# A change to a kernel

A Trainium2 kernel in Tile. Each change is traced through the code before it is run; then its result is given, and at the end why.

## The inputs

From the reference program:

~~~python
D_MODEL = 1024
BATCH = 1
SEQ = 512
DEPTH = 2
N_MIXERS = 2
BLOCK_Q = 128
EPS = 1e-6
FOX_HEADS = 16
FOX_HEAD_DIM = D_MODEL // FOX_HEADS
FOX_IN = 3 * D_MODEL + FOX_HEADS
FORGET_BIAS_INIT = 3.0
MLA_HEADS = 16
MLA_Q_RANK = 384
MLA_KV_RANK = 256
MLA_NOPE_DIM = 64
MLA_ROPE_DIM = 32
MLA_V_DIM = 64
MLA_QK_DIM = MLA_NOPE_DIM + MLA_ROPE_DIM
MLA_IN = MLA_Q_RANK + MLA_KV_RANK + MLA_ROPE_DIM
ROPE_THETA = 10000.0
N_GROUPS = 4
EXPERTS_PER_GROUP = 4
N_EXPERTS = N_GROUPS * EXPERTS_PER_GROUP
TOP_K_IN_GROUP = 2
D_EXPERT = 256
N_FOX_LAYERS = (DEPTH + 1) // 2
N_MLA_LAYERS = DEPTH // 2
kernel_name = "fox_mla_hier_moe_adaln_trunk"
~~~

The reference program's inputs, by name, type and shape:

~~~text
x: float32 [1, 512, 1024]
c: float32 [1, 1024]
positions: int32 [1, 512]
w_ada: float32 [2, 1024, 6144]
b_ada: float32 [2, 6144]
mix_norm: float32 [2, 1024]
ffn_norm: float32 [2, 1024]
fox_w_in: float32 [1, 1024, 3088]
fox_b_f: float32 [1, 16]
fox_q_norm: float32 [1, 64]
fox_k_norm: float32 [1, 64]
fox_w_out: float32 [1, 1024, 1024]
mla_w_in: float32 [1, 1024, 672]
mla_q_lat_norm: float32 [1, 384]
mla_kv_lat_norm: float32 [1, 256]
mla_w_uq: float32 [1, 384, 1536]
mla_w_ukv: float32 [1, 256, 2048]
mla_q_norm: float32 [1, 96]
mla_k_norm: float32 [1, 96]
mla_w_out: float32 [1, 1024, 1024]
moe_w_grp: float32 [2, 1024, 4]
moe_b_grp: float32 [2, 4]
moe_w_rt: float32 [2, 1024, 16]
moe_b_rt: float32 [2, 16]
moe_w_gate: float32 [2, 16, 1024, 256]
moe_w_up: float32 [2, 16, 1024, 256]
moe_w_down: float32 [2, 16, 256, 1024]
~~~

## The kernel

This version passes the check below. Parts that the changes do not touch are left out, as marked.

~~~python
import math
from contextlib import ExitStack
import numpy as np
import concourse.bass as bass
import concourse.tile as tile
from concourse import mybir
F32 = mybir.dt.float32
F32R = mybir.dt.float32r
BF16 = mybir.dt.bfloat16
I32 = mybir.dt.int32
AF = mybir.ActivationFunctionType
OP = mybir.AluOpType
# ... lines 13 to 15 left out
P = 128
D = 1024
S = 512
NT = S // P
KC = D // P
# ... lines 21 to 24 left out
N_EXP = 16
D_EXP = 256
CAP = 100
N_OVF = 10
FOX_LAG = 2
MLA_LAG = 4
QR, KVR, RD = 384, 256, 32
QKD = 96
THETA = 10000.0
XE, PLACE = 3, 4
MRAW2, MRAW3 = (2, 1), 2
NRAW, NSP = 8, 4
W0, W1, WE = ("fadg", "fadg"), ("ddgg", "ddgg"), "dddg"
GB = 16
NFIRST = 2
HPOOL = (1, 3)
# ... lines 41 to 46 stand in the diff
    def __init__(self, ctx, tc, io):
        self.ctx, self.tc, self.nc, self.io = ctx, tc, tc.nc, io
    def setup(self):
        ctx, tc, nc = self.ctx, self.tc, self.nc
        pool = lambda name, bufs=1, **k: ctx.enter_context(tc.tile_pool(name=name, bufs=bufs, **k))
        self.const = pool("const")
        self.small = pool("small", 2)
        self.wraw = pool("wraw", NRAW)
        self.wsp = pool("wsp", NSP)
        self.psum = pool("psum", 1, space=PSUM)
        self.dram = pool("dram", 1, space=DRAM)
        c = self.const
        jp = self.wraw.tile([P, P], I32, name="jp", tag="wraw")
        nc.gpsimd.iota(jp, pattern=[[1, P]], base=0, channel_multiplier=-1)
        self.ident = c.tile([P, P], F32, name="ident")
        nc.vector.tensor_scalar(self.ident, jp, 0.0, None, op0=OP.is_equal)
# ... lines 63 to 71 left out
        nc.vector.tensor_scalar(self.ranks[1], self.ranks[3], -2.0, 1.0, op0=OP.mult, op1=OP.add)
        nc.vector.memset(self.ranks[2], -1.0)
        self.prow = c.tile([P, 1], F32, name="prow")
        nc.gpsimd.iota(self.prow, pattern=[[0, 1]], base=0, channel_multiplier=1,
                       allow_small_or_imprecise_dtypes=True)
        self.first32 = c.tile([P, 1], F32, name="first32")
        nc.vector.tensor_reduce(self.first32, self.ident[:, 0:P:32], axis=AX.X, op=OP.add)
        self.eps = c.tile([P, 1], F32, name="eps")
        nc.vector.memset(self.eps, EPS)
    def ps(self, tag, shape=(P, 512)):
        bufs = {"mm": 2, "s": 2, "pt": 2, "pv": 1, "ad": 1}[tag]
        return self.psum.tile([P, 512], F32, name="ps_" + tag, tag=tag, bufs=bufs)
    def mm3(self, out, lhs, rhs, start, stop):
        mm = self.nc.tensor.matmul
        (lh, ll), (rh, rl) = lhs, rhs
        mm(out, lh, rh, start=start, stop=False)
        mm(out, lh, rl, start=False, stop=False)
        mm(out, ll, rh, start=False, stop=stop)
    def split(self, shape, src, name, eng=None, pool=None):
        hi, lo = (pool.tile(shape, F32R, name=name + a) if pool else
                  self.wsp.tile(shape, F32R, name=name + a, tag="w" + a) for a in "hl")
        self.nc.scalar.copy(hi, src)
        (eng or self.nc.vector).tensor_sub(lo, src, hi.bitcast(F32))
        return hi, lo
    def rsqrt(self, ssq, n, inv_n, name, add=None):
        nc, sm = self.nc, self.small
        y = sm.tile([P, n], F32, name="rsy" + name)
        nc.scalar.activation(y, ssq, AF.Ln, bias=self.eps if add is None else add, scale=inv_n)
        nc.scalar.activation(y, y, AF.Exp, scale=-0.5)
        v = sm.tile([P, n], F32, name="rsv" + name)
        nc.vector.tensor_scalar(v, ssq, inv_n, EPS if add is None else add, op0=OP.mult, op1=OP.add)
# ... lines 103 to 105 left out
        nc.vector.scalar_tensor_tensor(y, t, 1.5, y, op0=OP.add, op1=OP.mult)
# ... lines 107 to 111 left out
    def cond(self):
# ... lines 113 to 115 left out
        cs = c.tile([P, KC], F32, name="csil")
        nc.scalar.activation(cs, cc, AF.Silu)
        self.crep = c.tile([P, KC, 32], F32, name="crep")
        nc.vector.tensor_copy(self.crep, cs.unsqueeze(2).to_broadcast([P, KC, 32]))
    def ada_load(self, i, pair, k):
        out = []
        for u in range(2):
            w = self.wraw.tile([P, D], F32, name="wraw", tag="wraw")
            self.nc.sync.dma_start(w, _ap(self.io["w_ada"], i * D * 6 * D + k * P * 6 * D + (2 * pair + u) * D,
                                          [[6 * D, P], [1, D]]))
            out.append(w)
        return out
    def advance(self, work):
        while work:
            if next(work[0], self) is not self:
                return
            work.pop(0)
    def ada(self, i, pair, rows):
        nc, sm = self.nc, self.small
        bias, norm = (self.wraw.tile([P, 512], F32, name=f"ab{u}", tag="wraw") for u in range(2))
        nc.sync.dma_start(bias, _ap(self.io["b_ada"], i * 6 * D + pair * 2 * D, [[512, 4], [0, 32], [1, 512]]))
        if pair != 1:
            g0 = 64 if pair == 0 else 0
            src = self.io["mix_norm" if pair == 0 else "ffn_norm"]
            nc.sync.dma_start(norm[g0:g0 + 64], _ap(src, i * D, [[512, 2], [0, 32], [1, 512]]))
        p = self.ps("ad")
        nxt = self.ada_load(i, pair, 0)
        for k in range(KC):
            ws, nxt = nxt, self.ada_load(i, pair, k + 1) if k + 1 < KC else None
            for g in range(4):
                nc.tensor.matmul(p[32 * g:32 * g + 32, :], self.crep[:, k, :],
                                 ws[g // 2][:, (g % 2) * 512:(g % 2) * 512 + 512],
# ... lines 148 to 152 left out
        if pair != 1:
            r = out[g0:g0 + 64]
            nc.vector.scalar_tensor_tensor(r, r, 1.0, norm[g0:g0 + 64], op0=OP.add, op1=OP.mult)
        rows[i, pair] = self.dram.tile([4, 512], F32, name=f"arows{i}{pair}")
        nc.sync.dma_start(rows[i, pair], out[0:P:32, :])
    def ada_first(self, pool):
        nc = self.nc
        bias, norm = (pool.tile([P, 2, 256], F32, name=f"ab{u}") for u in range(2))
        for half in range(2):
            part = lambda name, u: _ap(self.io[name], u * D + half * 512, [[256, 2], [0, 32], [1, 256]])
# ... lines 163 to 166 left out
            for k in range(KC):
                w = self.wraw.tile([P, 2, 512], F32, name="wraw", tag="wraw")
                nc.sync.dma_start(w, _ap(self.io["w_ada"], k * P * 6 * D + half * 512, [[6 * D, P], [D, 2], [1, 512]]))
# ... lines 170 to 175 left out
            rows = pool.tile([P, 256], F32, name=f"arows{half}")
            nc.vector.tensor_add(rows, p, bias[:, half, :])
            r = rows[64:]
            nc.vector.scalar_tensor_tensor(r, r, 1.0, norm[64:, half, :], op0=OP.add, op1=OP.mult)
            t = self.ps("pt").rearrange("p (c r) -> p c r", c=4)[:, 0:2, :]
            for c in range(2):
                nc.tensor.transpose(t[:, c, :], rows[:, c * P:(c + 1) * P], self.ident)
# ... lines 183 to 185 left out
    def bcast(self, pool, rows, u, name):
        t = pool.tile([P, D], F32, name=name)
        self.nc.sync.dma_start(t[0:1, :], _ap(rows, u * D, [[0, 1], [1, D]]))
        self.nc.gpsimd.partition_broadcast(t, t[0:1, :])
        return t
    def rms(self, xt, junk, table=False):
        nc = self.nc
        ssq = self.small.tile([P, 1], F32, name="xss")
        sq = nc.scalar.activation(junk, xt, AF.Square, accum_out=ssq)
        with self.exp_ln(sq) if table else ExitStack():
            return self.rsqrt(ssq, 1, 1.0 / D, "x")
# ... lines 197 to 211 left out
    def first_rows(self, pool, x, hT, begin):
# ... lines 213 to 215 left out
        for t in range(NT):
            xt = x[t]
# ... lines 218 to 223 left out
        for half in range(2):
# ... lines 225 to 234 left out
            begun = next(begin)
# ... lines 236 to 240 left out
            pair = tuple(pool.tile([P, 13, P], F32R, name=f"pt{x}{b}") for x in "hl")
# ... lines 242 to 261 left out
    def prob_T(self, pr, i, PT):
# ... lines 263 to 266 left out
        sl = (slice(None), slice(i, 4 * i + 1, 3), slice(None))
# ... lines 268 to 330 left out
    def fox_begin(self, hT, pool):
        nc = self.nc
        mm = nc.tensor.matmul
        ps = [self.ps("mm" if t < 2 else "s") for t in range(NT)]
        f = self.ps("ad")
        ws, wfs = {}, None
        def rows(t, ks):
# ... lines 338 to 360 left out
    def fox_weights(self, pr, units=range(4)):
        W = 3 * D + H
        out = []
        for u in units:
            raw = self.wraw.tile([P, 2, 3, P], F32, name="wraw", tag="wraw")
# ... lines 366 to 368 left out
            hi, lo = self.split([P, 2, 384], raw.rearrange("p k a f -> p k (a f)"), "wq")
            out += [(hi[:, k, :], lo[:, k, :]) for k in range(2)]
        return out
    def fox_proj(self, ws, hT, t):
        ts = slice(t * P, t * P + P)
        p = self.ps("mm")
        for k in range(KC):
            self.mm3(p[:, :384], [x[:, k, ts] for x in hT], ws[k], k == 0, k == KC - 1)
        return p
    def fox_norm(self, p, t, qn, V2, pool):
# ... lines 379 to 383 left out
        nc.vector.tensor_reduce(ssq, sq, axis=AX.X, op=OP.add)
# ... lines 385 to 388 left out
        nc.scalar.copy(V2[:, t, :, 0:HD], pv)
        nc.vector.tensor_sub(V2[:, t, :, HD:], pv, V2[:, t, :, 0:HD].bitcast(F32))
    def fox_stack(self, qn, g2, pool, slots):
        nc = self.nc
        QS, KH = (slots.tile([P, 2, 512], F32R, name=n, tag=n, bufs=2) for n in ("QS", "KH"))
        KL = pool.tile([P, 512], F32R, name="KL", tag="KL", bufs=2)
        for u in range(2):
# ... lines 396 to 398 left out
            for e in range(2):
                a = slice(e * HD, (e + 1) * HD)
                b = slice((1 - e) * HD, (2 - e) * HD)
                hi = (QS if u == 0 else KH)[:, e, :]
                nc.scalar.activation(hi[a, :], p[a, :], AF.Copy, scale=g2[a, u:u + 1])
                lo = QS[b, e, :] if u == 0 else KL[a, :]
                nc.vector.scalar_tensor_tensor(lo, p[a, :], g2[a, u:u + 1], hi[a, :].bitcast(F32),
# ... lines 406 to 409 left out
    def fox(self, hT, begun, oT, pool, slots, fills):
# ... lines 411 to 413 left out
        def proj(pr, product):
            qn = slots.tile([P, NT, 256], F32, name="qn", tag="qn", bufs=1)
            V2 = slots.tile([P, NT, 2, 2 * HD], F32R, name="V2", tag="V2", bufs=3)
# ... lines 417 to 420 left out
            yield self.fox_stack(qn, self.foxg, pool, slots), V2
        def attend(pr, st, fill):
            (QS, KH, KL), V2 = st
            for e in range(2):
                h = 2 * pr + e
                a = slice(e * HD, (e + 1) * HD)
                negc = pool.tile([P, 512], F32, name="negc", tag="negc", bufs=1)
                nc.sync.dma_start(negc, _ap(cumd, h * S, [[0, P], [1, S]]))
# ... lines 429 to 441 left out
        ps, f, early = begun
        cumd = self.forget(f, pool)
        state = {0: [x for x in proj(0, ps.__getitem__)][-1]}
        def steps():
            for pr in range(H // 2):
                nxt = None
                if pr + 1 < H // 2:
                    ws = self.fox_weights(pr + 1) if pr else early
                    nxt = proj(pr + 1, lambda t, ws=ws: self.fox_proj(ws, hT, t))
                    next(nxt)
                def fill(n, nxt=nxt, pr=pr):
# ... lines 453 to 456 left out
                    if n % 2 and pr > 0:
                        self.advance(fills)
                yield from attend(pr, state.pop(pr), fill)
        self.pipeline(steps(), FOX_LAG)
    def rope_tables(self, pool):
# ... lines 462 to 477 left out
        nc.vector.tensor_scalar(k, ang, 1.0 / (2 * math.pi), magic, op0=OP.mult, op1=OP.add)
        nc.vector.tensor_single_scalar(k, k, -magic, op=OP.add)
# ... lines 480 to 482 left out
        for cc in (c1, c2, c3):
            nc.vector.scalar_tensor_tensor(ang, k, -cc, ang, op0=OP.mult, op1=OP.add)
# ... lines 485 to 490 left out
        nc.vector.tensor_scalar(cos, cos, -1.0, math.pi / 2, op0=OP.mult, op1=OP.add)
        self.last_sin = nc.scalar.activation(cos, cos, AF.Sin)
        return cos, sin
    def mla_prep(self, tables, pool, tmp):
# ... lines 495 to 498 left out
        for u, name in enumerate(("mla_q_norm", "mla_k_norm")):
            sc = -(QKD ** -0.5) if u == 0 else 1.0
            row = tmp.tile([P, RD], F32, name=f"mgr{u}")
            nc.sync.dma_start(row, _ap(io[name], HD, [[0, P], [1, RD]]))
            if u == 0:
                nc.vector.tensor_single_scalar(row, row, sc, op=OP.mult)
            col = pool.tile([QKD, 1], F32, name=f"mgc{u}")
            nc.vector.memset(col[HD:QKD, :], 1.0)
            nc.sync.dma_start(col[0:HD, :], _ap(io[name], 0, [[1, HD], [1, 1]]))
            if u == 0:
                nc.vector.tensor_single_scalar(col[0:HD, :], col[0:HD, :], sc, op=OP.mult)
            T = [pool.tile([P, NT, 2, half], F32, name=f"mt{u}{v}") for v in range(2)]
            gb = lambda a: row[:, a * half:(a + 1) * half].unsqueeze(1).to_broadcast([P, NT, half])
            nc.vector.tensor_mul(T[0][:, :, 0, :], cos, gb(0))
            nc.vector.tensor_mul(T[0][:, :, 1, :], cos, gb(1))
            nc.vector.scalar_tensor_tensor(T[1][:, :, 0, :], sin, -1.0, gb(1), op0=OP.mult, op1=OP.mult)
            nc.vector.tensor_mul(T[1][:, :, 1, :], sin, gb(0))
            out.append((T, col))
        return out
    def rope(self, pool, x, n, T, eng):
        half = RD // 2
        t = pool.tile([P, n, 2, half], F32, name="ropet", tag="ropet", bufs=1)
        eng.tensor_mul(t[:, :, 0, :], x[:, :, 1, :], T[1][:, :, 0, :])
# ... lines 522 to 528 stand in the diff
        shd = self.dram.tile([1, W], F32, name="shd")
        out = []
        for c0, n, per in ((0, QR, 2), (QR, KVR + RD, 3)):
            ps = self.ps("pv")
# ... lines 533 to 539 stand in the diff
                    nc.tensor.matmul(ps[g, :n], SH[:, k:k + 1].to_broadcast([P, 32]), raw[:, k - k0, :], start=(k < 4),
                                     stop=(k >= 4), tile_position=(0, k % 4 * 32), skip_group_check=True)
                raws.append((raw, k0, kn, n))
                if c0 == 0:
                    ws += self.gain_split(raws.pop(), G, self.wsp)
            r = self.small.tile([P, 512], F32, name="arows", bufs=1)
            nc.scalar.copy(r[:, :n], ps[:, :n])
            ps = self.ps("pv")
            nc.tensor.matmul(ps[0:1, :n], self.first32, r[:, :n], start=True, stop=True)
            nc.vector.tensor_copy(r[0:1, :n], ps[0:1, :n])
            nc.sync.dma_start(shd[:, c0:c0 + n], r[0:1, :n])
            out.append(ws or raws)
        return out, G, shd
    def gain_split(self, part, G, pool, **bufs):
        nc = self.nc
        raw, k0, kn, n = part
        hi, lo = (pool.tile([P, kn, n], F32R, name="wl" + a, tag="w" + a, **bufs) for a in "hl")
        for a in range(kn):
            g = G[:, k0 + a:k0 + a + 1]
            nc.scalar.activation(hi[:, a, :], raw[:, a, :], AF.Copy, scale=g)
# ... lines 560 to 566 stand in the diff
                    for n, r in (("cqT", QR), ("kvT", KVR)))
        kr = lat.tile([P, NT, RD], F32, name="kr")
        krs = lat.tile([P, NT], F32, name="krs")
# ... lines 570 to 578 stand in the diff
                nc.vector.tensor_sub(hT[1][sl], p, hT[0][sl].bitcast(F32))
            ri = lat.tile([P, 1], F32, name=f"xr{t}")
            junk = pool.tile([P, D], BF16, name="hj", tag="hj")
            nc.vector.tensor_copy(ri, self.rms(xt, junk, t == 0))
            rs.append(ri)
        for c0, n, dst, gname, rank in ((0, QR, cqT, "mla_q_lat_norm", QR),
                                        (QR, KVR + RD, kvT, "mla_kv_lat_norm", KVR)):
            gain = pool.tile([P, rank], F32, name="latg", tag="latg", bufs=2)
            nc.sync.dma_start(gain, _ap(io[gname], 0, [[0, P], [1, rank]]))
            shb = pool.tile([P, 384], F32, name="shb", tag="shb", bufs=2)
            nc.sync.dma_start(shb[:, :n], _ap(shd, c0, [[0, P], [1, n]]))
            ws = wq if c0 == 0 else [w for part in wkv for w in self.gain_split(part, G, pool, bufs=3)]
            for t in range(NT):
                ts = slice(t * P, t * P + P)
                p = self.ps("mm")
                for k in range(KC):
                    self.mm3(p[:, :n], [x[:, k, ts] for x in hT], ws[k], k == 0, k == KC - 1)
                pr = pool.tile([P, 384], F32, name="lpr", tag="lpr", bufs=2)
                nc.vector.scalar_tensor_tensor(pr[:, :n], p[:, :n], rs[t], shb[:, :n], op0=OP.mult, op1=OP.add)
# ... lines 598 to 610 left out
                for a in range(m):
                    nc.scalar.copy(dst[a][:, 0, ts], q[:, a, :])
                    nc.vector.tensor_sub(dst[a][:, 1, ts], q[:, a, :], dst[a][:, 0, ts].bitcast(F32))
        return cqT, kvT, kr, krs
    def mla_weights(self, g, eng):
# ... lines 616 to 618 left out
        for k0, kn in ((0, 2), (2, 1)):
            raw = self.wraw.tile([P, kn, 384], F32, name="wraw", tag="wraw")
            nc.sync.dma_start(raw, _ap(io["mla_w_uq"], k0 * P * WQ + g * 384, [[WQ, P], [P * WQ, kn], [1, 384]]))
            hi, lo = self.split([P, kn, 384], raw, "wq", eng)
            wq += [(hi[:, a, :], lo[:, a, :]) for a in range(kn)]
        raw = self.wraw.tile([P, 2, 512], F32, name="wraw", tag="wraw")
        nc.sync.dma_start(raw, _ap(io["mla_w_ukv"], g * 512, [[WK, P], [P * WK, 2], [1, 512]]))
        hi, lo = self.split([P, 2, 512], raw, "wkv", eng)
        return wq, [(hi[:, a, :], lo[:, a, :]) for a in range(2)]
    def mla_proj(self, ws, latents, Tq, t, qn, kn, V2, pool, eng, tag):
        nc, sm = self.nc, self.small
        cqT, kvT, kr, krs = latents
        wq, wk = ws
        half = RD // 2
        ts = slice(t * P, t * P + P)
        pq = self.ps("mm")
# ... lines 635 to 640 left out
        nc.scalar.copy(qn, pq[:, :384].rearrange("p (h d) -> p h d", d=QKD))
        nc.scalar.copy(V2[:, :, 0:HD], pk[:, :, HD:])
        nc.scalar.copy(kn[:, :, 0:HD], pk[:, :, 0:HD])
# ... lines 644 to 646 left out
        nc.scalar.activation(sq[:, :, QKD:], kn[:, :, 0:HD], AF.Square)
        ssq = sm.tile([P, 8], F32, name="ssq")
        nc.vector.tensor_reduce(ssq[:, 0:4], sq[:, :, 0:QKD], axis=AX.X, op=OP.add)
        nc.vector.tensor_reduce(ssq[:, 4:8], sq[:, :, QKD:], axis=AX.X, op=OP.add)
        nc.vector.tensor_scalar(ssq[:, 4:8], ssq[:, 4:8], krs[:, t:t + 1], None, op0=OP.add)
        r = self.rsqrt(ssq, 8, 1.0 / QKD, "q")
        eng.tensor_mul(qn, qn, r[:, 0:4].unsqueeze(2).to_broadcast([P, 4, QKD]))
        eng.tensor_mul(kn[:, :, 0:HD], kn[:, :, 0:HD], r[:, 4:8].unsqueeze(2).to_broadcast([P, 4, HD]))
        eng.tensor_mul(kn[:, :, HD:], kr[:, t, :].unsqueeze(1).to_broadcast([P, 4, RD]),
# ... lines 656 to 658 left out
    def mla(self, latents, prep, oT, pool, slots, fills):
        nc = self.nc
        kr = latents[2]
# ... lines 662 to 665 left out
        def proj(ws, engs, tag):
            out = [], [], []
            yield None
            for t in range(NT):
                qn = pool.tile([P, 4, QKD], F32, name="qn", tag="qn", bufs=8)
                kn = pool.tile([P, 4, QKD], F32, name="kn", tag="kn", bufs=8)
                if t % 2 == 0:
                    V4 = slots.tile([P, 2, 4, 2 * HD], F32R, name="V2", tag="V2", bufs=4)
                V2 = V4[:, t % 2]
                for a, b in zip(out, (qn, kn, V2)):
                    a.append(b)
                self.last_rope = self.mla_proj(ws, latents, Tq, t, qn, kn, V2, pool, engs[t % len(engs)], tag)
                yield None
            yield out
        def stack(st, hl):
            T = []
            for u, gain in enumerate((gq, gk)):
                p = self.ps("mm")
                for t in range(NT):
                    nc.tensor.transpose(p[:QKD, t * P:(t + 1) * P], st[u][t][:, hl, :], self.ident)
# ... lines 686 to 689 left out
                T.append((hi, lo))
# ... lines 691 to 695 left out
        def steps():
            for g in range(4):
                nxt = None
                if g < 3:
                    nxt = proj(weights.pop(g + 1), (nc.gpsimd,), "mm")
                    next(nxt)
                for hl in range(4):
                    h = 4 * g + hl
                    PT = PTs[h % len(PTs)]
                    for i in range(NT):
                        def first(i=i, h=h, hl=hl, g=g, nxt=nxt):
# ... lines 707 to 710 left out
                            if nxt and (hl, i) in POS:
                                next(nxt)
                                if (hl, i) == POS[-1]:
# ... lines 714 to 718 left out
                            if (hl, i) in FPOS:
                                self.advance(fills)
                            return r
                        def second(pr_, i=i, h=h, g=g, hl=hl, PT=PT):
                            self.prob_T(pr_, i, PT)
                            if i == NT - 1:
                                V2 = state[g][2]
                                self.pv(pool, lambda j, a: V2[j][:, a, :], PT, h, hl, oT)
                        yield first, second
        self.pipeline(steps(), MLA_LAG)
        while fills:
            self.advance(fills)
# ... lines 731 to 736 left out
    def proj_out(self, pool, oS, wsrc, g1, x_in, after, finish):
# ... lines 738 to 742 left out
        for c in range(2):
            ws = []
            for u in range(4):
                raw = self.wraw.tile([P, 2, 512], F32, name="wraw", tag="wraw")
                nc.sync.dma_start(raw, _ap(wsrc, 2 * u * P * D + c * 512, [[D, P], [P * D, 2], [1, 512]]))
                ws.append(self.split([P, 2, 512], raw, "wo", nc.gpsimd if u % 2 else None))
            cs = slice(c * 512, (c + 1) * 512)
            for t in range(NT):
                p = self.ps("mm")
# ... lines 752 to 756 left out
                y = pool.tile([P, 512], F32, name="yo", tag="yo", bufs=2)
# ... lines 758 to 761 left out
    def moe_const(self):
# ... lines 763 to 774 left out
        nc.gpsimd.iota(self.i16, pattern=[[1, N_EXP]], base=0, channel_multiplier=0,
                       allow_small_or_imprecise_dtypes=True)
# ... lines 777 to 779 left out
        nc.gpsimd.iota(self.slot0, pattern=[[1, CAP]], base=0, channel_multiplier=0,
                       allow_small_or_imprecise_dtypes=True)
        row = c.tile([1, P], BF16, name="tokp")
        nc.gpsimd.iota(row, pattern=[[1, P]], base=0, channel_multiplier=0, allow_small_or_imprecise_dtypes=True)
        self.toks = []
        for sign, ones in ((-1.0, self.ranks[2]), (1.0, self.ranks[0])):
            base = c.tile([1, NT, N_EXP], BF16, name=f"tok{sign}")
# ... lines 787 to 790 left out
    def router_weights(self, layer, SH, G, pool):
        nc, io = self.nc, self.io
        NR = 4 + N_EXP
        raw = pool.tile([P, KC, NR], F32, name="wr")
# ... lines 795 to 809 left out
    def moe_token(self, x, G, SH, wr, lg, t, pool):
        nc = self.nc
        w, b = wr
        xT = pool.tile([P, KC, P], F32, name="xTr", tag="xTr", bufs=2)
# ... lines 814 to 820 left out
        rows = slice(t * P, (t + 1) * P)
# ... lines 822 to 825 left out
    def moe_last(self, x, G, SH, wr, lg, pool):
# ... lines 827 to 829 left out
        rows = slice(t * P, S)
# ... lines 831 to 833 left out
        for half in range(2):
            cs = slice(half * 512, half * 512 + 512)
            h.append(pool.tile([P, 512], F32, name="hh", tag="yo", bufs=2))
            xT = pool.tile([P, KC, P], F32, name="xTr", tag="xTr", bufs=2) if half else \
# ... lines 838 to 852 left out
        for half in range(2):
            cs = slice(half * 512, half * 512 + 512)
# ... lines 855 to 860 left out
    def dispatch(self, lg, mp, pool, tmp):
        nc = self.nc
        V = nc.vector
        T = lambda name, shape, dt=F32: pool.tile(list(shape), dt, name=name)
# ... lines 865 to 869 left out
        d, before = tmp.tile(b5, F32, name="rd"), T("rbf", [P, 5 * NT, 4])
        ohg, A = T("ohg", b4), T("A", b16, BF16)
        for t0, t1 in ((0, NT - 1), (NT - 1, NT)):
            f, n = fives[:, 5 * t0:5 * t1], [P, 5 * (t1 - t0), 4, 4]
            u, ts = d[:, 5 * t0:5 * t1], slice(t0, t1)
            V.tensor_tensor(u, f.unsqueeze(2).to_broadcast(n), f.unsqueeze(3).to_broadcast(n), op=OP.subtract)
            V.tensor_tensor(u, u, self.beats.unsqueeze(1).to_broadcast(n), op=OP.is_ge)
            V.tensor_reduce(before[:, 5 * t0:5 * t1], u, axis=AX.X, op=OP.add)
# ... lines 878 to 881 left out
        before = before.rearrange("p (t g) j -> p t g j", t=NT)
        tok = lambda p: p[:, 0:NT * N_EXP].rearrange("p (t e) -> p t e", t=NT)
        diff, rest = tok(self.ps("pt")), tok(self.ps("pt"))
        own = lambda c, n: A[:, c:c + 1, :].to_broadcast([P, n, N_EXP])
        for out, tri, terms in ((diff, 1, self.toks[0]), (rest, 3, self.toks[1])):
            mm = [(out, a, b) for a, b in terms] + [(out, self.ranks[tri], A)]
            for c in range(NT):
                if c < NT - 1 and tri == 1:
                    mm.append((out[:, c + 1:, :], self.ranks[0], own(c, NT - 1 - c)))
                if c:
                    mm.append((out[:, 0:c, :], self.ranks[2 if tri == 1 else 0], own(c, c)))
            for n, (o, a, b) in enumerate(mm):
                nc.tensor.matmul(o, a, b, start=(n == 0), stop=(n == len(mm) - 1), skip_group_check=True)
        rk = mp.tile([P, NT, N_EXP], F32, name="rk1")
        V.tensor_mul(rk, diff, A)
        V.tensor_add(rk, rk, rest)
        yield rk
        cnt = self.ps("pt")[:, 0:N_EXP]
# ... lines 900 to 906 left out
        V.tensor_reduce(s, eg, axis=AX.X, op=OP.add)
# ... lines 908 to 911 left out
        m1, m2, oh, we = T("m1", b4), T("m2", b4), T("oh1", b44), T("we", b44)
        V.tensor_reduce(m1, le, axis=AX.X, op=OP.max)
        V.tensor_single_scalar(oh, ex, 0.5, op=OP.is_lt)
        V.scalar_tensor_tensor(we, oh, -3.0e38, le, op0=OP.mult, op1=OP.add)
# ... lines 916 to 918 left out
        V.tensor_single_scalar(m1, m2, 1.0, op=OP.add)
# ... lines 920 to 922 left out
        V.tensor_mul(we, oh, bc3(m1))
        V.scalar_tensor_tensor(oh, ex, 1.0, bc3(m2), op0=OP.is_equal, op1=OP.mult)
        V.tensor_add(we, we, oh)
# ... lines 926 to 930 left out
        ce = T("ce", [P, N_EXP])
        V.tensor_copy(ce, cnt)
        nt, tm, end = T("nt", [P, N_EXP]), T("ntm", [P, N_EXP]), mp.tile([P, N_EXP], F32, name="ovend")
        V.tensor_single_scalar(nt, ce, CAP + 0.5, op=OP.is_gt)
        for a in range(2, (S - 1) // CAP + 1):
            V.tensor_single_scalar(tm, ce, a * CAP + 0.5, op=OP.is_gt)
            V.tensor_add(nt, nt, tm)
        V.tensor_tensor_scan(end, self.one16, nt, 0.0, OP.mult, OP.add)
        base = mp.tile([P, N_EXP], F32, name="ovbase")
        V.tensor_sub(base, end, nt)
        novf = mp.tile([P, 1], I32, name="novf")
        V.tensor_copy(novf, end[:, N_EXP - 1:N_EXP])
        yield end, base, novf
    def slots(self, rk, aux, pool, name, bufs=1):
        nc = self.nc
        V = nc.vector
        oh = pool.tile([P, NT, CAP], BF16, name="oh", tag="oh" + name, bufs=bufs)
        V.tensor_tensor(oh, self.slot0.unsqueeze(1).to_broadcast([P, NT, CAP]),
                        rk.unsqueeze(2).to_broadcast([P, NT, CAP]), op=OP.is_equal)
        q = self.picked(oh, aux)
        gi = pool.tile([CAP, 1], I32, name="gi", tag="gi" + name, bufs=GB if bufs > 1 else 1)
        self.placed = V.tensor_single_scalar(gi, q[:, 0:1], S / 2, op=OP.add)
        return gi, self.weights(q[:, 1:], pool, name, bufs) if aux.shape[-1] > 1 else None, oh
    def picked(self, oh, aux):
        n = aux.shape[-1]
        q = self.ps("pv")
        for t in range(NT):
            self.nc.tensor.matmul(q[:CAP, 0:n], oh[:, t, :], aux[:, t, :], start=(t == 0), stop=(t == NT - 1))
        return q[:CAP, 0:n]
    def weights(self, parts, pool, name, bufs=1):
        w = pool.tile([CAP, 1], F32, name="sw", tag="sw" + name, bufs=bufs)
        self.nc.vector.tensor_reduce(w, parts, axis=AX.X, op=OP.add)
        return w
    def load_up(self, gate, up, pool):
        out = []
        for u in range(4):
            raw = pool.tile([P, 2, 512], F32, name="wraw")
            for b, w in enumerate((gate, up)):
                self.nc.sync.dma_start(raw[:, :, b * 256:(b + 1) * 256],
                                       w[u * 256:(u + 1) * 256, :].rearrange("(k p) f -> p k f", p=P))
            out.append(raw)
        return out
    def load_down(self, down, pool):
        out = []
        for u in range(2):
            raw = pool.tile([P, D], F32, name="wraw", kind=1)
            self.last_down = self.nc.sync.dma_start(raw, down[u * P:(u + 1) * P, :])
            out.append(raw)
        return out
    def moe_load(self, layer, ring, raws, downs):
        wg, wu, wd = (self.io[n] for n in ("moe_w_gate", "moe_w_up", "moe_w_down"))
        for e in range(N_EXP + 1):
            if e < N_EXP:
                raws.append(self.load_up(wg[layer, e], wu[layer, e], ring))
            if e > 0:
                downs.append(self.load_down(wd[layer, e - 1], ring))
            yield
    def split_down(self, raw, held=(None, None)):
        hi, lo = (p.tile([P, D], F32R, name="wd" + x, tag="wd" + x, bufs=2) for p, x in zip(self.wdp, "hl"))
        with self.after(held[0]):
            self.nc.scalar.copy(hi, raw)
        with self.after(held[1]):
            self.nc.vector.tensor_sub(lo, raw, hi.bitcast(F32))
        return hi, lo
    def expert_split(self, raws, eng=None, pool=None):
        return [self.split([P, 2, 512], r, "we", eng, pool) for r in raws]
    def after(self, ins):
        return self.tc.issue_after(ins.ins) if ins else ExitStack()
    def gather(self, gi, xe):
        return self.nc.gpsimd.indirect_dma_start(
            out=xe, out_offset=None, in_=self.hd, in_offset=bass.IndirectOffsetOnAxis(ap=gi, axis=0),
            bounds_check=S - 1, oob_is_err=True)
    def expert_in(self, xe, pool):
        nc = self.nc
        xT = tuple(pool.tile([P, KC, CAP], F32R, name="xT" + x, tag="xT" + x, bufs=2) for x in "hl")
        for half in range(2):
            p = self.ps("pt").rearrange("p (k t) -> p k t", k=4)[:, :, :CAP]
            for k in range(4):
                nc.tensor.transpose(p[:, k, :], xe[:, (half * 4 + k) * P:(half * 4 + k + 1) * P],
                                    self.ident[:CAP, :CAP])
            sl = (slice(None), slice(half * 4, half * 4 + 4), slice(None))
            h = nc.scalar.copy(xT[0][sl], p)
            l = nc.vector.tensor_sub(xT[1][sl], p, xT[0][sl].bitcast(F32))
        self.fed = h, l
        return xT
    def expert_up(self, ws, xT, w, pool):
        nc = self.nc
        p = self.ps("s")[:CAP]
        for k in range(KC):
            self.mm3(p, [x[:, k, :] for x in xT], [x[:, k % 2, :] for x in ws[k // 2]], k == 0, k == KC - 1)
        a = pool.tile([CAP, D_EXP], F32, name="sil", tag="sil", bufs=2)
# ... lines 1022 to 1028 stand in the diff
            nc.tensor.transpose(q[:, k, :], a[:, k * P:(k + 1) * P], self.ident[:CAP, :CAP])
        ws, parts = ws
        hT = pool.tile([P, 2, CAP], F32, name="hT", tag="hT", bufs=2)
        nc.scalar.copy(hT, q)
        hs = tuple(pool.tile([P, CAP], F32R, name="hs" + x, tag="hs" + x, bufs=2) for x in "hl")
        nc.scalar.copy(hs[0], q[:, 0, :])
        nc.vector.tensor_sub(hs[1], q[:, 0, :], hs[0].bitcast(F32))
        y = pool.tile([CAP, D], F32, name="ye", tag="ye", bufs=2)
        for c in range(2):
            cs = slice(c * 512, (c + 1) * 512)
            p = self.ps("mm")[:CAP]
# ... lines 1040 to 1053 stand in the diff
                self.gathered = self.gather(gi[e], xes[e])
        placed = []
        for e in range(PLACE):
            with self.after(placed[-2] if e > 1 else None):
                place(e, 1)
            placed.append(self.placed)
            if e < XE - 1:
                fetch(e)
        self.placed = placed[XE - 2]
        ep = yield
        q = self.ps("pv")[:CAP, 0:3 * PLACE].rearrange("p (e c) -> p e c", c=3)
        for e in range(PLACE):
            for t in range(NT):
                self.nc.tensor.matmul(q[:, e, :], oh[e][:, t, :], self.aux[:, t, e, 1:], start=(t == 0),
                                      stop=(t == NT - 1), skip_group_check=True)
        f = ep.tile([CAP, PLACE], F32, name="sw0")
        self.nc.vector.tensor_reduce(f, q, axis=AX.X, op=OP.add)
        for e in range(PLACE):
            w[e] = f[:, e:e + 1]
        ws = {0: []}
        for u, x in enumerate(W0[lay]):
            with self.after({"f": None, "a": self.last_add, "d": placed[XE - 2], "g": self.gathered}[x]):
                ws[0].append(self.split([P, 2, 512], raws[0][u], "we", None if x == "d" else self.nc.gpsimd))
        for e in range(N_EXP + 1):
            if e < N_EXP:
                while len(raws) < N_EXP and len(raws) < e + AHEAD or len(downs) <= e:
                    next(loads, None)
                if e not in ws:
                    ws[e] = [self.split([P, 2, 512], w, "we", self.nc.gpsimd if x == "g" else None)
                             for w, x in zip(raws[e], W1[lay] if e == 1 else WE)]
                fetch(e + XE - 1)
                place(e + PLACE)
                for a in ((0, 1) if e == 0 else (e + 1,)):
                    if a < N_EXP:
                        xT[a] = self.expert_in(xes[a], ep)
                if e == 0:
                    held = self.fed
# ... lines 1091 to 1097 stand in the diff
        V = nc.vector
        n = nc.values_load(novf[0:1, 0:1], min_val=0, max_val=N_OVF)
        with tc.If(n > 0):
            it = mp.tile([P, 1], F32, name="ovit")
            V.memset(it, 0.0)
            with tc.For_i(0, n, 1):
                T = lambda name, shape, dt=F32: mp.tile(list(shape), dt, name="ov" + name)
                m, ej, oh, off = T("m", [P, N_EXP]), T("e", [P, 1]), T("oh", [P, N_EXP]), T("off", [P, 1])
                V.tensor_scalar(m, end, it, None, op0=OP.is_le)
                V.tensor_reduce(ej, m, axis=AX.X, op=OP.add)
                ei = T("ei", [P, 1], I32)
                V.tensor_copy(ei, ej)
                V.tensor_scalar(oh, self.i16, ej, None, op0=OP.is_equal)
                V.tensor_mul(m, oh, base)
                V.tensor_reduce(off, m, axis=AX.X, op=OP.add)
                V.tensor_sub(off, it, off)
                V.tensor_scalar(off, off, float(CAP), float(CAP), op0=OP.mult, op1=OP.add)
                V.tensor_single_scalar(it, it, 1.0, op=OP.add)
                sel = T("sel", [P, NT, N_EXP])
                V.tensor_mul(sel, rk1, oh.unsqueeze(1).to_broadcast([P, NT, N_EXP]))
                rk = T("rk", [P, NT])
                V.tensor_reduce(rk, sel, axis=AX.X, op=OP.add)
                V.tensor_scalar(rk, rk, off, None, op0=OP.subtract)
                new, turn = T("new", [P, NT]), T("turn", [P, NT])
                V.tensor_single_scalar(new, rk, -0.5, op=OP.is_gt)
                V.tensor_scalar(turn, rk, CAP - S - 0.5, float(S), op0=OP.is_lt, op1=OP.mult)
                V.tensor_add(rk, rk, turn)
                pa = T("pa", [P, NT, 4, N_EXP])
                V.tensor_mul(pa, self.aux.rearrange("p t e c -> p t c e"),
                             oh.unsqueeze(1).unsqueeze(1).to_broadcast([P, NT, 4, N_EXP]))
                af = T("af", [P, NT, 4])
                V.tensor_reduce(af, pa, axis=AX.X, op=OP.add)
# ... lines 1130 to 1132 left out
                gi, w, _ = self.slots(rk, ab, mp, "v")
                ev = nc.values_load(ei[0:1, 0:1], engines=[mybir.EngineType.SP], min_val=0, max_val=N_EXP - 1)
                one = lambda a: a[layer][bass.ds(ev, 1)].rearrange("e k f -> (e k) f")
                ws = self.expert_split(self.load_up(one(io["moe_w_gate"]), one(io["moe_w_up"]), raw), None, sp)
                down = self.load_down(one(io["moe_w_down"]), raw)
                xe = xp.tile([CAP, D], F32, name="xe", tag="xe", bufs=XE)
                self.gather(gi, xe)
                a = self.expert_up(ws, self.expert_in(xe, mp), w, mp)
                self.expert_down(a, (down, self.split_down(down[0])), gi, g2, mp)
class Ring:
    def __init__(self, *slots):
        self.slots, self.at = list(slots), [0, 0]
    def tile(self, shape, dtype, name, kind=0):
        turn = self.slots[kind]
        pool, tag, bufs = turn[self.at[kind] % len(turn)]
        self.at[kind] += 1
        return pool.tile(shape, dtype, name=name, tag=tag, bufs=bufs)
def body(ctx, tc, io, out):
    K = Trunk(ctx, tc, io)
    nc = tc.nc
    K.setup()
# ... lines 1154 to 1160 left out
    rows = {}
    outs = lambda: [oo.pool.tile([P, 2, S], F32, name=f"oT{u}", tag="oT", bufs=4) for u in range(4)]
    two = lambda pool: tuple(pool.tile([P, KC, S], F32R, name="hT" + a) for a in "hl")
    x_in = x2
    for layer in range(2):
        if layer == 0:
            sl = Pool("slots0")
            hp = Pool("hT0")
            hT = two(hp.pool)
            with tc.tile_pool(name="nrm0", bufs=1) as nm:
                K.cond()
                tables = K.rope_tables(nm)
                xs = K.first_load(nm, x2)
                prep = K.mla_prep(tables, K.const, nm)
                begun = K.first_rows(nm, xs, hT, K.fox_begin(hT, nm))
            K.moe_const()
            oo = Pool("o0", "right")
            oT = outs()
            with tc.tile_pool(name="fox", bufs=1) as fp:
                K.fox(hT, begun, oT, fp, sl.pool, [K.ada(0, 1, rows), K.ada(0, 2, rows), K.ada(1, 0, rows)])
        else:
            oo = Pool("o1", "right")
            oT = outs()
            sl = Pool("slots1")
# ... lines 1185 to 1191 stand in the diff
            hT = two(hp.pool)
        K.split_o(oT, hT)
        mo = Pool(f"moe{layer}", "right")
        g2 = K.bcast(mo.pool, rows[layer, 2], 1, "g2")
        a, o, w = lambda tag, n: (sl.pool, tag, n), (oo.pool, "oT", 4), (K.wraw, "wraw", NRAW)
        if layer == 0:
            v, q, k = a("V2", 3), a("QS", 2), a("KH", 2)
            ring = Ring([v, a("qn", 1), o, o, o, v, w, w, w, w, w, w, w, w, o, v], [q, k, q, k])
        else:
            l, v = a("lt", 5), a("V2", 4)
            ring = Ring([l] * 5 + [w] * 8, [v] * 4 + [o] * 4)
        K.hd = K.dram.tile([S, D], F32, name=f"hd{layer}")
        K.xd = out.rearrange("b s d -> (b s) d") if layer else K.dram.tile([S, D], F32, name="xd")
        rt = Pool(f"rt{layer}", "right")
        g1 = rt.pool.tile([P, D], F32, name="g1")
        nc.sync.dma_start(g1, _ap(rows[layer, 1], 0, [[0, P], [1, D]]))
        SH2, G2 = K.bcast(rt.pool, rows[layer, 1], 1, "SH2"), K.bcast(rt.pool, rows[layer, 2], 0, "G2")
        wr = K.router_weights(layer, K.columns(rt.pool, rows[layer, 1], 1, "SH2c"),
                              K.columns(rt.pool, rows[layer, 2], 0, "G2c"), rt.pool)
        lg = mo.pool.tile([P, NT, 4 + N_EXP], F32, name="lg")
        K.proj_out(rt.pool, hT, io["mla_w_out" if layer else "fox_w_out"], g1, x_in,
                   lambda t, x: K.moe_token(x, G2, SH2, wr, lg, t, rt.pool),
                   lambda x: K.moe_last(x, G2, SH2, wr, lg, rt.pool))
        hp.close()
        mraw2 = Pool(f"mrawb{layer}")
        ring.slots[1] += [(mraw2.pool, "wraw", MRAW2[layer])] * MRAW2[layer]
        xe = Pool(f"xe{layer}")
        raws, downs = [], []
        loads = K.moe_load(layer, ring, raws, downs)
        for _ in range(NPRE):
# ... lines 1222 to 1228 stand in the diff
        rt.close()
        mraw3 = Pool(f"mrawc{layer}", "right")
        K.wdp = (xe.pool, mraw3.pool)
# ... lines 1232 to 1241 stand in the diff
        xe.close()
        mraw2.close()
        mraw3.close()
        mo.close()
        oo.close()
        sl.close()
        x_in = K.xd
_INS = ["x", "c", "positions", "w_ada", "b_ada", "mix_norm", "ffn_norm", "fox_w_in", "fox_b_f", "fox_q_norm",
        "fox_k_norm", "fox_w_out", "mla_w_in", "mla_q_lat_norm", "mla_kv_lat_norm", "mla_w_uq", "mla_w_ukv",
        "mla_q_norm", "mla_k_norm", "mla_w_out", "moe_w_grp", "moe_b_grp", "moe_w_rt", "moe_b_rt", "moe_w_gate",
        "moe_w_up", "moe_w_down"]
def kernel(**inputs):
    import concourse.bacc as bacc
    from concourse.bass_utils import run_bass_kernel_spmd
    nc = bacc.Bacc("TRN2", target_bir_lowering=False, num_devices=1)
    arrays, io = {}, {}
    for name in _INS:
        a = np.ascontiguousarray(inputs[name])
        arrays[f"in_{name}_dram"] = a
        io[name] = nc.dram_tensor(f"in_{name}_dram", a.shape, mybir.dt.from_np(a.dtype), kind="ExternalInput").ap()
    out = nc.dram_tensor("out_0_dram", (1, S, D), F32, kind="ExternalOutput").ap()
# ... lines 1263 to 1266 left out
~~~

## The check

Each version is built for the chip and then run in the instruction-level simulator with its race detector on. The run must end, and the outputs must be finite and agree with the reference within bounds. A version can fail by a data race, a semaphore race, a deadlock, NaN or inf, wrong values, a read of memory that it has not written, or a refusal by the build. The simulator fills memory that was never written with NaN and refuses most reads of bytes that still belong to an earlier tile. Tile gives a tile its slot at its first write; tiles of one tag take their slots in the order in which the code first writes them, while other ready work may be reordered; a deadlock over slots is found when the kernel is built.

## Change 1, to the kernel above

~~~diff
--- before.py
+++ after.py
@@ -41,6 +41,7 @@
 POS = ((0, 1), (0, 3), (1, 1), (1, 3))
 FPOS = ((1, 3), (2, 1), (2, 3), (3, 1), (3, 3))
 NPRE, AHEAD = 3, 3
+KEPT = (2, 0)
 def _ap(t, offset, ap):
     return bass.AP(tensor=t.tensor, offset=t.offset + offset, ap=ap)
 class Trunk:
@@ -522,7 +523,7 @@
         eng.tensor_mul(t[:, :, 1, :], x[:, :, 0, :], T[1][:, :, 1, :])
         eng.tensor_mul(x, x, T[0])
         return eng.tensor_add(x, x, t)
-    def mla_begin(self, rows):
+    def mla_begin(self, rows, ring):
         nc = self.nc
         W = QR + KVR + RD
         SH, G = self.columns(self.const, rows, 0, "SH1"), self.columns(self.const, rows, 1, "G1")
@@ -533,7 +534,8 @@
             raws, ws = [], []
             for k0 in range(0, KC, per):
                 kn = min(per, KC - k0)
-                raw = self.wraw.tile([P, kn, n], F32, name="wraw", tag="wraw")
+                raw = ring.tile([P, kn, n], F32, name="wraw") if c0 == 0 else \
+                    self.wraw.tile([P, kn, n], F32, name="wraw", tag="wraw")
                 nc.sync.dma_start(raw, _ap(self.io["mla_w_in"], k0 * P * W + c0, [[W, P], [P * W, kn], [1, n]]))
                 for k in range(k0, k0 + kn):
                     g = slice(k % 4 * 32, k % 4 * 32 + 32)
@@ -560,7 +562,7 @@
             nc.vector.scalar_tensor_tensor(lo[:, a, :], raw[:, a, :], g, hi[:, a, :].bitcast(F32),
                                            op0=OP.mult, op1=OP.subtract)
         return [(hi[:, a, :], lo[:, a, :]) for a in range(kn)]
-    def mla_latents(self, x, begun, lat, pool, slots, fills):
+    def mla_latents(self, x, kept, begun, lat, pool, slots, fills):
         nc, sm, io = self.nc, self.small, self.io
         (wq, wkv), G, shd = begun
         cqT, kvT = ([slots.tile([P, 2, 512], F32R, name=f"{n}{a}", tag="lt", bufs=5) for a in range(r // P)]
@@ -570,9 +572,17 @@
         hT = tuple(pool.tile([P, KC, S], F32R, name="xT" + a) for a in "hl")
         rs = []
         for t in range(NT):
-            self.advance(fills)
             xt = pool.tile([P, D], F32, name="xl", tag="xl", bufs=2)
             nc.sync.dma_start(xt, x[t * P:(t + 1) * P, :])
+            self.advance(fills)
+            for c in range(2):
+                cs = slice(c * 512, (c + 1) * 512)
+                p = self.ps("s")
+                mm = [(oh[:, t * P:(t + 1) * P], y[:, cs]) for oh, parts in kept for y in parts]
+                for n, (a, b) in enumerate(mm):
+                    nc.tensor.matmul(p, a, b, start=(n == 0), stop=(n == len(mm) - 1))
+                nc.vector.tensor_add(xt[:, cs], xt[:, cs], p)
+            nc.sync.dma_start(x[t * P:(t + 1) * P, :], xt)
             for half, p in self.transposed(xt):
                 sl = (slice(None), slice(half * 4, half * 4 + 4), slice(t * P, t * P + P))
                 nc.scalar.copy(hT[0][sl], p)
@@ -1022,7 +1032,7 @@
         nc.scalar.activation(a, p[:, 0:D_EXP], AF.Silu)
         nc.vector.scalar_tensor_tensor(a, a, w, p[:, D_EXP:], op0=OP.mult, op1=OP.mult)
         return a
-    def expert_down(self, a, ws, gi, g2, pool):
+    def expert_down(self, a, ws, gi, g2, pool, at=None):
         nc = self.nc
         q = self.ps("ad")[:, 0:D_EXP].rearrange("p (k t) -> p k t", k=2)[:, :, :CAP]
         for k in range(2):
@@ -1040,14 +1050,30 @@
             self.mm3(p, hs, [x[:, cs] for x in parts], True, False)
             nc.tensor.matmul(p, hT[:, 1, :], ws[1][:, cs], start=False, stop=True)
             nc.vector.tensor_mul(y[:, cs], p, g2[:CAP, cs])
+        if at is not None:
+            parts = tuple(self.wraw.tile([CAP, D], F32R, name="yk" + x, tag="wraw") for x in "hl")
+            oh = self.wraw.tile([CAP, S], F32R, name="yo", tag="wraw")
+            nc.vector.tensor_scalar(oh, self.row, at, None, op0=OP.is_equal)
+            for c in range(2):
+                cs = slice(c * 512, (c + 1) * 512)
+                nc.scalar.copy(parts[0][:, cs], y[:, cs])
+                nc.vector.tensor_sub(parts[1][:, cs], y[:, cs], parts[0][:, cs].bitcast(F32))
+            return oh, parts
         nc.gpsimd.indirect_dma_start(
             out=self.xd, out_offset=bass.IndirectOffsetOnAxis(ap=gi, axis=0), in_=y, in_offset=None,
             bounds_check=S - 1, oob_is_err=True, compute_op=OP.add)
-    def moe(self, lay, rk, g2, loads, raws, downs, xp):
-        gi, oh, w, xes, xT, mid = {}, {}, {}, {}, {}, {}
+    def moe(self, lay, rk, g2, loads, raws, downs, xp, kept):
+        gi, oh, w, xes, xT, mid, at = {}, {}, {}, {}, {}, {}, {}
+        if KEPT[lay]:
+            self.row = xp.tile([CAP, S], BF16, name="row")
+            self.nc.gpsimd.iota(self.row, pattern=[[1, S]], base=-S // 2, channel_multiplier=0,
+                                allow_small_or_imprecise_dtypes=True)
         def place(e, n=4):
             if e < N_EXP:
                 gi[e], w[e], oh[e] = self.slots(rk[:, :, e], self.aux[:, :, e, 0:n], xp, "", PLACE + 2)
+                if e >= N_EXP - KEPT[lay]:
+                    at[e] = xp.tile([CAP, 1], F32, name="at", tag="at", bufs=KEPT[lay])
+                    self.nc.vector.tensor_single_scalar(at[e], gi[e], -S / 2, op=OP.add)
         def fetch(e):
             if e < N_EXP:
                 xes[e] = xp.tile([CAP, D], F32, name="xe", tag="xe", bufs=XE)
@@ -1091,7 +1117,8 @@
                 mid[e] = self.expert_up(ws[e], xT[e], w[e], ep)
             if e > 0:
                 parts = self.split_down(downs[e - 1][0], held if e < 3 else (None, None))
-                self.expert_down(mid[e - 1], (downs[e - 1], parts), gi[e - 1], g2, ep)
+                k = self.expert_down(mid[e - 1], (downs[e - 1], parts), gi[e - 1], g2, ep, at.get(e - 1))
+                kept += [k] if k else []
         yield
     def overflow(self, layer, rk1, end, base, novf, g2, xp, mp, raw, sp):
         nc, tc, io = self.nc, self.tc, self.io
@@ -1185,7 +1212,7 @@
             with tc.tile_pool(name="lat", bufs=1) as lat:
                 with tc.tile_pool(name="mlh", bufs=1) as mh:
                     fills = [K.ada(1, 1, rows), K.ada(1, 2, rows)]
-                    latents = K.mla_latents(x_in, begun, lat, mh, sl.pool, fills)
+                    latents = K.mla_latents(x_in, kept, begun, lat, mh, sl.pool, fills)
                 with tc.tile_pool(name="mla", bufs=1) as mp:
                     K.mla(latents, prep, oT, mp, sl.pool, fills)
             hp = Pool("hT1")
@@ -1222,7 +1249,8 @@
             next(loads)
         route = K.dispatch(lg, mo.pool, xe.pool, rt.pool)
         rk = next(route)
-        work = K.moe(layer, rk, g2, loads, raws, downs, xe.pool)
+        kept = []
+        work = K.moe(layer, rk, g2, loads, raws, downs, xe.pool, kept)
         next(work)
         with K.after(K.placed):
             further = next(route)
@@ -1232,10 +1260,10 @@
         ring.slots[1 - layer] += [(mraw3.pool, "wraw", MRAW3)] * MRAW3
         with tc.tile_pool(name=f"ex{layer}", bufs=1, side="right") as ex:
             work.send(ex)
+            again = [u for u in ring.slots[0] + ring.slots[1] if u[0] in (sl.pool, oo.pool)]
             if layer == 0:
                 with K.after(K.last_down):
-                    begun = K.mla_begin(rows[1, 0])
-            again = [u for u in ring.slots[0] + ring.slots[1] if u[0] in (sl.pool, oo.pool)]
+                    begun = K.mla_begin(rows[1, 0], Ring(again))
             K.overflow(layer, rk, *further, g2, xe.pool, ex,
                        Ring([(mraw3.pool, "wraw", MRAW3)] * MRAW3, [(mraw2.pool, "wraw", MRAW2[layer])] * MRAW2[layer]),
                        Ring(again[:8]))
~~~

### Trace

1. The diff, hunk by hunk.
- `KEPT = (2, 0)`: two experts of layer 0 take a new path, none of layer 1.
- `mla_begin(rows, ring)`: the four `c0 == 0` raws leave tag `wraw` for a ring over slots of `sl` and `oo`. The `c0 == QR` raws stay in `self.wraw`.
- `mla_latents`: each trip adds one-hot matmuls into PSUM tag `s`, adds them to `xt`, and stores `xt` back to `x`. `advance(fills)` moves below the load.
- `expert_down`: with `at` set, it makes `oh` and two `parts` in tag `wraw` and returns instead of scattering.
- `moe`: adds `row` and `at`, and fills the list `kept`.
- Driver: `kept` is passed along, and `again` is formed before `mla_begin`.

2. Which experts are kept? `if e >= N_EXP - KEPT[lay]` gives e = 14 and 15. Both reach `place(e + PLACE)` (from e = 10 and 11), so `at[14]` and `at[15]` exist. `expert_down` for them runs in trips 15 and 16. For 0 to 13, `at.get` returns None and the scatter stays. In layer 1 `at` is empty and `self.row` is never needed.

3. Are the new values right? `row` counts -256 to 255, and bf16 holds these integers exactly. `gi` had `S / 2` added, so `gi - 256` is the same centred token number. `is_equal` makes a [100, 512] one-hot. Each matmul contracts 100 partitions, M = 128, N = 512, fp32 output: one 2 KiB bank. Per half there are 2 experts × 2 parts = 4 matmuls, start on the first and stop on the fourth. `y` is split into hi and lo, so the sum is y up to rounding. The one-hot sits in an F32R tile written by VectorE. All operands sit in SBUF at partition 0.

4. Is the added vector op legal? `tensor_add(xt[:, cs], xt[:, cs], p)` has one PSUM input, within the limit that the Trainium skill's PSUM page gives for VectorE. The DRAM store to `x[t]` follows the load of the same rows and the overflow's accumulates in code; Tile tracks those accesses, and a reader of `x_in` later comes after the store. No order is left to a queue.

5. Is the new ring legal? `Ring(again)` begins with units `V2`, `qn`, `oT`, `oT`. The raws are [128, 2, 384] fp32 = 3072 bytes per partition, against `V2` [128, 4, 2, 128] = 4096, `qn` 4096 and `oT` 4096. They fit. Each is consumed by `gain_split(raws.pop(), G, self.wsp)` inside `mla_begin`, into four pairs of `wh`/`wl`, and NSP is 4.

6. Now tag `wraw`, pool bufs `NRAW` = 8. The writers, in code order near the end of layer 0: the expert raws; `oh`, hi, lo of expert 14; the same for expert 15; then the `c0 == QR` raws. Do the expert raws stand in the way? Expert 15's are read by `split` in trip 15 before `expert_down` of 14 in code, and nothing holds them afterwards. The kept tiles can get slots: 3 + 3 = 6.

7. How long do those six live? Their readers are `oh[:, t * P:(t + 1) * P], y[:, cs]` in the `mla_latents` loop for t = 0 to 3. Every one of the six is read in trip t = 3, so none is released before that trip.

8. The raws of `c0 == QR`: `range(0, KC, 3)` gives k0 = 0, 3, 6, with kn = 3, 3, 2: three tiles. Only `c0 == 0` pops inside `mla_begin`; these three go out in `raws` and are next read at `for part in wkv for w in self.gain_split(part, G, pool, bufs=3)` in `mla_latents`. So 6 + 3 = 9 tiles are wanted together out of 8 slots. Before the change the three were alone, with transient companions.

9. Can the ninth get a slot some other way? It is the raw with k0 = 6. Slots could come from a kept tile (after t = 3 matmuls) or from the raws k0 = 0 and 3 (after `gain_split` in `mla_latents`). Both stand after `K.overflow` in the code. Could they run ahead of it?

10. First route, the kept matmuls. They write `self.ps("s")`, two bufs. Overflow's `expert_up` also writes an `s` tile, earlier in the code, so within the tag its first write comes first. Overflow's `expert_up` needs `w` from `self.slots`, whose `picked` writes `self.ps("pv")`, one buf. That `pv` tile comes after the two `pv` tiles of the second `mla_begin` pass. The first of them accumulates with `start=(k < 4)` … `stop=(k >= 4)` over k = 0 to 7, and k = 6, 7 read the ninth raw. The circle: ninth raw → kept t = 3 matmuls → `s` after overflow → overflow's `pv` → `mla_begin`'s `pv` → ninth raw.

11. Second route, `gain_split` of k0 = 0 or 3. It writes tiles of pool `mlh`, opened after overflow and after the closing of `xe`, `mraw2`, `mraw3`, `mo`, `oo` and `sl`. Overflow still uses `sl` and `oo` through `Ring(again[:8])`. It stands behind a `tc.If` that is a discrete unit which waits, by step 10, for `mla_begin`. For this to come to the rescue, it would have to be hoisted over that control-flow block and into space not yet released; the `If` and the pool closings stand against that. The exact addresses depend on omitted lines (1185 on are partly hidden), so this rests on the order of the block.

12. Does anything else ease it? `fills` (`ada`) takes still more `wraw` tiles in `mla_latents`, all behind the ninth in tag order. The `c0 == 0` ring saves only transient tiles, not the three held ones. The `If` may be skipped at run time, but slots are settled at build.

13. Other places: `xl` has two bufs and `xt` is written twice before its reads, which Tile orders. `at` has bufs 2 for two tiles. `row` costs 1 KiB and `at` a few bytes of `xe`'s pool; the total cannot be formed.

14. Weighing: values and operand rules look sound. The certain fault is nine simultaneous `wraw` tiles against eight, with every release behind the overflow block, which itself needs the ninth's matmuls. The forecast is a deadlock over slots found at the build.

Verdict before the run: it deadlocks (chance of passing: 8 in 100).

### Result

The version deadlocked.

~~~text
DeadlockException: Deadlock detected!
Tile wraw_6317 (needed by I-6318, InstDMACopy from kernel.py::539) is waiting for a slot of tag 'wraw' (without tag= or offset=, a tile's tag is its name) of pool 'wraw' (bufs=8); all of that tag's slots are held by wraw_6307, wraw_6312, ykh_6212, ykh_6246, ykl_6213, ykl_6247, yo_6214, yo_6248.
If the tiles on a line above must be live at the same time, raise bufs= for their tag or give some of them another tag.
  line 1291, in kernel: with tile.TileContext(nc, schedule_with_timeline_sim=True) as tc, ExitStack() as ctx:
~~~

## Trying a fix

Step 8 found it: six held `yo`, `ykh` and `ykl` tiles plus `wraw_6307` and `wraw_6312` fill the eight slots, and `wraw_6318` is the third `c0 == QR` raw. Each `yo` fills half a slot, so sharing one tile leaves five plus three.

~~~diff
--- before.py
+++ after.py
@@ -1033,5 +1033,5 @@
         nc.vector.scalar_tensor_tensor(a, a, w, p[:, D_EXP:], op0=OP.mult, op1=OP.mult)
         return a
-    def expert_down(self, a, ws, gi, g2, pool, at=None):
+    def expert_down(self, a, ws, gi, g2, pool, at=None, n=0):
         nc = self.nc
         q = self.ps("ad")[:, 0:D_EXP].rearrange("p (k t) -> p k t", k=2)[:, :, :CAP]
@@ -1053,5 +1053,7 @@
         if at is not None:
             parts = tuple(self.wraw.tile([CAP, D], F32R, name="yk" + x, tag="wraw") for x in "hl")
-            oh = self.wraw.tile([CAP, S], F32R, name="yo", tag="wraw")
+            if n == 0:
+                self.hot = self.wraw.tile([CAP, max(KEPT), S], F32R, name="yo", tag="wraw")
+            oh = self.hot[:, n, :]
             nc.vector.tensor_scalar(oh, self.row, at, None, op0=OP.is_equal)
             for c in range(2):
@@ -1118,5 +1120,5 @@
             if e > 0:
                 parts = self.split_down(downs[e - 1][0], held if e < 3 else (None, None))
-                k = self.expert_down(mid[e - 1], (downs[e - 1], parts), gi[e - 1], g2, ep, at.get(e - 1))
+                k = self.expert_down(mid[e - 1], (downs[e - 1], parts), gi[e - 1], g2, ep, at.get(e - 1), len(kept))
                 kept += [k] if k else []
         yield
~~~

Two one-hots of 2 KiB fill one 4 KiB slot, so the third raw gets the eighth and `mla_begin` can finish before the overflow. The `ada` tiles then wait for the kept matmuls or `gain_split`, neither of which needs `ada` in the printed lines. Pool sizes do not grow by the patch. The margin is zero slots, and hidden lines or a fault in the new residual path could still show; success is more likely than not. Chance of passing: 72 in 100.

The patched version passed the check.

The pass confirms that one shared one-hot tile brings the holders down to eight slots. It does not prove the residual path on a chip, where the patched version was not run. One slip in the cause: "`wraw_6318` is the third" raw; the message names `wraw_6317`, and I-6318 is the DMA. The patch cures the fault for the check and keeps the change. It leaves no spare slot, so `ada` loads still wait for a release.

## Why change 1 failed

The rule is the message's own: tiles that must be live together need as many slots in their tag. `mla_begin` holds three raws in the original kernel too, but there no kept tile shared the tag, which left five of the `NRAW` slots free. `max(KEPT)` one-hots in one tile take 2 × 512 × 4 = 4096 bytes per partition, the size of a `[P, D]` F32 tile, so the slot does not grow.

On a chip. The build stops while the instructions are being ordered, so no program exists and nothing reaches a chip.

The trace in hindsight. Steps 6 to 8 decided it, and their count holds. One slip: step 13, "`xt` is written twice before its reads"; each `tensor_add` reads the half of `xt` that the load wrote before it writes that half again. A second is in step 11, "1185 on are partly hidden": lines 1185 to 1191 stand in the diff, and the only left-out lines after them are 1263 to 1266, in `kernel`.

The circle through `s` and `pv` in step 10 follows from printed lines but is not in the message, which names only the slots. Step 11 rested partly on `Pool`, whose definition is left out, and on a guess that nothing is hoisted over the `tc.If`; the result settles only that no release rescued the ninth tile. The failing version never ran, so it tested none of the value judgments of steps 3 to 5; the patched version keeps those parts and passed.

To carry over. When a change parks results in a shared tag until a later phase, add every tile of that tag that is still held between the first write and the last read, including older holders such as raws kept for a later `gain_split`, and compare the sum with `bufs`. A larger sum is a deadlock only where no slot can be released without the tile that waits; the `ada` tiles of the patched version wait too, and it passed.
